# A change to a kernel

A Trainium2 kernel in Tile. Each change is traced through the code before it is run; then its result is given, and at the end why.

## The inputs

From the reference program:

~~~python
D_MODEL = 1024
BATCH = 1
SEQ = 512
DEPTH = 1
HEAD_DIM = 64
N_ATTN_HEADS = 8
N_HGRN_HEADS = 8
ATTN_WIDTH = N_ATTN_HEADS * HEAD_DIM
HGRN_WIDTH = N_HGRN_HEADS * HEAD_DIM
MIX_WIDTH = ATTN_WIDTH + HGRN_WIDTH
IN_PROJ_WIDTH = 3 * ATTN_WIDTH + 4 * HGRN_WIDTH
DILATED_CONFIGS = ((128, 1), (512, 4), (2048, 16))
ATTN_BLOCK = 128
HGRN_CHUNK = 32
N_GROUPS = 4
EXPERTS_PER_GROUP = 8
N_EXPERTS = N_GROUPS * EXPERTS_PER_GROUP
EXPERT_TOP_K = 2
D_EXPERT = 512
MOE_BLOCK = 128
EPS = 1e-6
DEPTH_2 = 2
GRID_W = 64
CTX_LEN = 256
N_EVEN = (DEPTH_2 + 1) // 2
N_ODD = DEPTH_2 // 2
D_FF = 4 * D_MODEL
N_MOD = 6
F32 = jnp.float32
MLA_HEADS = 8
MLA_NOPE = 64
MLA_ROPE = 32
MLA_V = 64
MLA_QK = MLA_NOPE + MLA_ROPE
MLA_Q_RANK = 3 * D_MODEL // 8
MLA_KV_RANK = D_MODEL // 4
ROPE_THETA = 10000.0
Q_BLOCK = 128
GLA_HEADS = 4
GLA_DK = 64
GLA_DV = 128
GLA_GATE_RANK = 16
GLA_GATE_NORM = 16.0
GLA_CHUNK = 64
GDN_HEADS = 8
GDN_DK = 64
GDN_DV = 128
GDN_CONV = 3
GDN_CHUNK = 64
def setup_inputs(seed=0):
    out = dict(first_inputs(seed))
    for name, value in second_inputs(seed + 1).items():
        if name != "x":
            out[name + "_2"] = value
    return out
def setup_inputs(seed=0):
    import zlib
    import numpy as np
    out = dict(_drawn_inputs(seed))
    spreads = {}
    factors = {'b_group': 4.838,
     'b_router': 4.939,
     'norm1_w_2': 2.678,
     'mla_q_norm_2': 8.0,
     'mla_w_uq_2': 3.189,
     'mla_kv_norm_2': 8.0,
     'gla_gate_bias_2': 8.0,
     'gla_o_norm_2': 7.632,
     'gdn_o_norm_2': 27.261,
     'norm2_w_2': 5.972}
    for name, (base, spread) in spreads.items():
        noise = np.random.default_rng([zlib.crc32(name.encode()), seed]).standard_normal(out[name].shape)
        drawn = base * np.exp(spread * noise) if base else spread * noise
        out[name] = jnp.asarray(drawn.astype(out[name].dtype))
    for name, factor in factors.items():
        out[name] = (out[name] * factor).astype(out[name].dtype)
    return out
~~~

## The kernel

This version passes the check below. Parts that the changes do not touch are left out, as marked.

~~~python
import math
from contextlib import ExitStack, contextmanager
import numpy as np
import concourse.bass as bass
import concourse.tile as tile
from concourse import mybir
F32 = mybir.dt.float32
F32R = mybir.dt.float32r
I32 = mybir.dt.int32
U32 = mybir.dt.uint32
AF = mybir.ActivationFunctionType
ALU = mybir.AluOpType
PSUM = bass.MemoryType.PSUM
AX = mybir.AxisListType
P = 128
# ... lines 16 to 57 left out
def consts_b2():
# ... lines 59 to 62 left out
    row, col = np.floor(t / 64), t % 64
# ... lines 64 to 77 left out
    same = p // 64 == f // 64
# ... lines 79 to 107 left out
class Ref:
# ... lines 109 to 115 left out
    def rearrange(self, *a, **k):
        return self._do("rearrange", a, k)
# ... lines 118 to 122 left out
    def shape(self):
# ... lines 124 to 129 left out
    def region(self):
        row = self.base.row
        p0, f0 = divmod(self.d.offset, row)
        p1, f1 = p0, f0
        for st, n in self.d.ap:
# ... lines 135 to 142 left out
    def __init__(self, make, row, tag=None, bufs=0, psum=False, dram=False, name=""):
        self._make, self.row, self.tag, self.bufs, self.psum, self.dram, self.name = make, row, tag, bufs, psum, dram, name
# ... lines 145 to 158 left out
        self.next = {}
    def tile(self, shape, dtype, name=None, tag=None, bufs=1, padded_shape=None):
        row = int(np.prod(shape[1:]))
        key = (tuple(shape), dtype)
        d = self.rec.dummies.get(key)
        if d is None:
            d = self.rec.dummies[key] = self.rec.dummy.dram_tensor(f"d{len(self.rec.dummies)}", tuple(shape), dtype, kind="Internal").ap()
        if tag is None:
            return Ref(Base(lambda _: self.pool.tile(list(shape), dtype, name=name, bufs=bufs), row, psum=self.psum, name=name), d)
        k = dict(padded_shape=padded_shape) if padded_shape is not None else {}
        def make(slot):
            if slot is None:
                slot = self.next[tag] = (self.next.get(tag, -1) + 1) % bufs
            return self.pool.tile(list(shape), dtype, name=name, tag=f"{tag}{slot}", bufs=1, **k)
        return Ref(Base(make, row, (id(self.pool), tag), bufs, self.psum, name=name), d)
# ... lines 174 to 184 left out
class Rec:
# ... lines 186 to 209 left out
    def call(self, eng, method, a, k):
# ... lines 211 to 229 left out
        mode = None
        if eng == "tensor":
            mode = tuple(32 if v <= 32 else 64 if v <= 64 else 128 for v in (a[1].shape[0], int(np.prod(a[1].shape[1:]))))
        elif eng == "gpsimd" and method != "memset" or eng == "vector" and sum(not r.base.psum for r in reads) > 1:
            mode = "port"
        if eng == "tensor":
            m, n = (int(np.prod(r.shape[1:])) for r in a[1:3])
            extra = c * (0.6 if method == "matmul" and m <= 64 and a[1].shape[0] <= 64 else 1.0)
            if method == "matmul":
                rows = n * (4 if a[1].d.dtype == F32 else 1) / 2.4 * a[1].shape[0] * min(m, 128) / 16384
# ... lines 240 to 242 left out
        if eng == "tensor" and u is not None and u.eng == "tensor" and u.key is out.base and u.cost < (600 if self.fine else 3000) and u.mode == mode:
            u.calls.append((eng, method, a, k))
# ... lines 245 to 247 left out
        else:
# ... lines 249 to 253 left out
            self.units.append(u)
# ... lines 255 to 263 left out
    def cost(self, eng, method, a, k, out, reads):
        n = int(np.prod(out.shape[1:])) if len(out.shape) > 1 else 1
        if eng == "tensor":
            if method == "transpose":
                return 55.0 + 0.43 * max(n, out.shape[0]), LAT
            kk, m = a[1].shape[0], int(np.prod(a[1].shape[1:]))
            n = int(np.prod(a[2].shape[1:]))
# ... lines 271 to 276 left out
        if method in ("dma_start", "indirect_dma_start"):
            size = min(int(np.prod(v.shape)) for v in [out] + reads[:1])
# ... lines 279 to 284 left out
        n = max([n] + [int(np.prod(r.shape[1:])) for r in reads])
# ... lines 286 to 305 left out
    def edges(self):
# ... lines 307 to 309 left out
        for u in self.units:
            u.need = [v.idx for b in u.need or () for v, _, w in b.acc if w]
            for ref, w in u.uses:
                b = ref.base
                if b.first is None:
# ... lines 315 to 317 left out
                    bases.append(b)
# ... lines 319 to 323 left out
                for v, r, vw in b.acc:
# ... lines 325 to 327 left out
                    if not (w and v is not u and reg[0] <= r[0] and r[1] <= reg[1] and reg[2] <= r[2] and r[3] <= reg[3]):
                        keep.append((v, r, vw))
                b.acc = keep
                b.acc.append((u, reg, w))
        for u in self.units:
# ... lines 333 to 336 left out
            for v, lat in u.pred.items():
                self.units[v].succ.append((u.idx, lat))
# ... lines 339 to 350 left out
    def defer(self):
# ... lines 352 to 361 left out
        for i in sorted(lazy):
# ... lines 363 to 366 left out
            while todo and not u.need:
                for s, _ in U[todo.pop()].succ:
                    if s not in seen:
                        seen.add(s)
                        if s in lazy:
                            todo.append(s)
# ... lines 373 to 376 left out
            for p in u.need or list(U[user].pred):
# ... lines 378 to 383 left out
                if v is not None and v < i and v not in u.pred:
                    u.pred[v] = 0.0
                    U[v].succ.append((i, 0.0))
    def schedule(self):
# ... lines 388 to 393 left out
        for u in U:
            u.part = (u.ph or "").split(".")[0]
            members.setdefault(u.part, []).append(u.idx)
        for b in bases:
# ... lines 398 to 400 left out
            for k, n, part in [(b.tag, b.bufs, None)] + [(k, self.caps[k], b.cap[0].split(".")[0]) for k in b.cap if k in self.caps]:
                g = groups.setdefault(k, (n, np.zeros(N + 1, np.int32), part))
                g[1][b.first:b.last + 1] += 1
                b.groups.append(g)
# ... lines 405 to 419 left out
        mode = None
# ... lines 421 to 428 left out
        def tiles(u):
            at, new = 0.0, []
            for b in u.uses.values():
                if b.live:
                    at = max(at, b.start)
                else:
                    new.append(b)
            for n, b in enumerate(new):
# ... lines 437 to 445 left out
        while len(order) < N:
            best = None
            for e in self.ENG:
# ... lines 449 to 453 left out
                while c:
# ... lines 455 to 463 left out
                    put.append((p, i))
# ... lines 465 to 495 left out
            if e == "tensor":
# ... lines 497 to 499 left out
                for g, x in enumerate(clock):
# ... lines 501 to 504 left out
                for g, x in enumerate(clock):
# ... lines 506 to 512 left out
            order.append(i)
# ... lines 514 to 571 left out
class Stream:
    def __init__(self, b, T, parts=8):
        self.b, self.T, self.sb, self.parts = b, T, b.sb, parts
        self.nc, self.c, self.I = b.nc, b.c, b.I
        self.flip, self.fresh = 0, False
        self.halves = [slice(0, T)]
    def t(self, w=None, dt=F32, name="t"):
        return self.sb.tile([P, w or self.T], dt, name=self.b.nm(name), tag="t", bufs=self.b.nt, padded_shape=[P, 512])
    def small(self, shape, dt=F32, name="s"):
        n = int(np.prod(shape[1:]))
        t = self.sb.tile([shape[0], n], dt, name=self.b.nm(name), tag="s", bufs=32, padded_shape=[P, 32])
        return t if len(shape) == 2 else t.rearrange("p (a b) -> p a b", b=shape[2])
    def blk(self, n, dt=F32, name="k", w=None):
        w = w or self.T
        per, r = 512 // w, []
# ... lines 587 to 590 left out
    def pq(self):
        return self.b.pq()
    def copy(self, out, p):
        self.flip ^= 1
        (self.nc.scalar.copy if self.flip else self.nc.vector.tensor_copy)(out, p)
    def wunit(self, ap, need, cols):
        nc, r = self.nc, []
        for o in range(0, ap.shape[1], 512):
            w = min(512, ap.shape[1] - o)
# ... lines 600 to 604 left out
            nc.scalar.copy(wh, raw)
# ... lines 606 to 613 left out
    def gemmT(self, units, xs, evict, k0=0, cols=256, halves=0):
# ... lines 615 to 617 left out
        def unit(W, ws, sl, u):
# ... lines 619 to 625 left out
            n = W.shape[0]
            nk = W.shape[2] // cols
            for j in range(n):
                if len(ws) == j:
                    ws.append(self.wunit(W[j], xh, cols))
# ... lines 631 to 647 left out
        for u in range(halves, len(units)):
            nc.fine = fresh and u == 0
            unit(units[u], ws[u], slice(0, self.T), u)
        nc.fine = False
    def project(self, units, xs, evict, first=0):
        if len(self.halves) == 1:
            return self.gemmT(units, xs, evict)
        for i, k in enumerate((first, 1 - first)):
            self.gemmT([W[k:k + 1] for W in units], xs, evict, k0=4 * k, halves=i * len(units))
    def gemmN(self, units, xs, evict):
        xh, xl = xs
        NB = self.T // P
        fresh, self.fresh = self.fresh, False
        for u, W in enumerate(units):
# ... lines 662 to 664 left out
            n = W.shape[0]
            nk = W.shape[2] // 256
# ... lines 667 to 677 left out
    def rstds(self, groups, n, heads=1):
        nc, c, T = self.nc, self.c, self.T
        ones = c["blk64"] if heads == 2 else c["ones"]
        def squares(g, sl):
# ... lines 682 to 684 left out
            for k, x in enumerate(tiles):
                q = qs[k]
                nc.scalar.activation(q, x[:, sl], AF.Square, scale=float(n) ** -0.5)
                if k == len(tiles) - 1 and k > 6:
                    add.append(q)
# ... lines 690 to 698 left out
        if len(groups) > 1:
            made = [squares(g, slice(0, T)) for g in range(len(groups))]
        def spread(g, sl=slice(0, T)):
# ... lines 702 to 704 left out
            for i, a in enumerate(sums):
# ... lines 706 to 722 left out
    def split(self, h, l, v):
        self.nc.scalar.copy(h, v)
        self.nc.vector.tensor_sub(l, v, h)
    def split_all(self, v):
        xs = self.blk(len(v), F32R, "xh"), self.blk(len(v), F32R, "xl")
        for k, a in enumerate(v):
            self.split(xs[0][k], xs[1][k], a)
        return xs
    def norm(self, x, gain, shift=None, halves=False):
# ... lines 732 to 734 left out
        for sl in self.halves if halves else [slice(0, self.T)]:
# ... lines 736 to 746 left out
class B:
    def __init__(self, tc, I, O):
        self.tc, self.nc, self.I, self.O = tc, Rec(tc), I, O
        self.es = ExitStack()
        self.n = 0
    def nm(self, s):
        self.n += 1
        return f"{s}{self.n}"
    def start(self):
        nc, tc = self.nc, self.tc
        e = self.es.enter_context
# ... lines 758 to 764 left out
    def pq(self):
        return self.ps.tile([P, 512], F32, name=self.nm("pq"), tag="pq", bufs=8)
    def consts(self, pool, g):
        t = pool.tile(list(PACKED[g][0].shape), F32, name="const_" + g)
# ... lines 769 to 771 left out
    def x_tiles(self, name, pool=None, T=512, load=None):
        r = []
        for j in range(2):
            t = (pool or self.cp).tile([P, 4, T], F32, name=self.nm(name), tag=f"x{T}{j}", bufs=1)
# ... lines 776 to 779 left out
    def mixer1(self, s, out):
        nc, tc, I, c = self.nc, self.tc, self.I, self.c
# ... lines 782 to 799 left out
        s.gemmT([W[u] for u in range(6, 12)], xs, lambda m, p: (
            nc.vector.tensor_scalar(hT[m], p, -80.0, None, op0=ALU.max) if 4 <= m < 8 else s.copy(hT[m], p)))
        s.gemmN([W[12], W[13]], xs, lambda u, t, p: s.copy(iN[t][:, u * 256:(u + 1) * 256], p))
# ... lines 803 to 807 left out
        s.gemmT([W[u] for u in range(0, 4)], xs, lambda m, p: s.copy(qkT[m], p))
        s.gemmN([W[4], W[5]], xs, lambda u, t, p: s.copy(vN[t][:, u * 256:(u + 1) * 256], p))
# ... lines 810 to 814 left out
        s.project([I["w_out"][u] for u in range(4)], mh, lambda m, p, sl=slice(None): nc.vector.tensor_add(x[m][:, sl], x[m][:, sl], p), 1)
        out += x
    def attn1(self, s, qkT, vN, ga, mix):
        nc, tc, c = self.nc, self.tc, self.c
        ao = s.blk(4, name="ao")
        for hp in range(4):
# ... lines 821 to 825 left out
            for i in range(4):
                n = (i + 1) * P
                prs, pTs = [], []
                for a in range(2):
# ... lines 830 to 845 left out
                    nc.scalar.copy(pT[:, :n], t[:, :n])
                    pTs.append(pT)
# ... lines 848 to 852 left out
            nc.scalar.copy(ao[hp], po)
# ... lines 854 to 857 left out
    def hgrn(self, s, hT, iN, lb, oml, gain, mix):
# ... lines 859 to 861 left out
        for i in range(2):
            a = s.t(name="hA")
            nc.gpsimd.memset(a, 0.0)
            Am.append(a.rearrange("p (b j) -> p b j", b=4))
        mask = c["causT32"].bitcast(U32)[:, None, :].to_broadcast([P, 4, P])
        for p in range(4):
# ... lines 868 to 892 left out
            for bk in range(4):
# ... lines 894 to 897 left out
                vm.append(v)
# ... lines 899 to 902 left out
            nc.scalar.copy(kN, kps)
# ... lines 904 to 937 left out
            nc.scalar.copy(o, po)
# ... lines 939 to 942 left out
def moe(b, s, x, fill):
    nc, tc, c, I = b.nc, b.tc, b.c, b.I
    T = 512
    V = nc.vector
# ... lines 947 to 973 left out
    def R(*shape, keep=False):
        n = int(np.prod(shape))
        if keep:
            a = b.cp.tile([P, n], F32, name=b.nm("rk"))
# ... lines 978 to 982 left out
        if len(shape) == 1:
            return a
        names = "abcd"[:len(shape)]
        return a.rearrange(f"p ({' '.join(names)}) -> p {' '.join(names)}", **dict(zip(names, shape)))
    bc = lambda a, shape: a.to_broadcast([P] + list(shape))
    L = R(4, 36)
    V.tensor_copy(L, pt[:, :144].rearrange("p (t e) -> p t e", t=4))
    for t in range(4):
        for j in range(2):
# ... lines 992 to 995 left out
            s.copy(hr, p)
# ... lines 997 to 1029 left out
    V.tensor_scalar(g1, e2, 1.0, None, op0=ALU.add)
# ... lines 1031 to 1037 left out
    A = R(4, 32)
    V.tensor_add(A, E[0], E[1])
    pr = s.pq()
    for t in range(4):
        nc.tensor.matmul(pr[:, t * 32:(t + 1) * 32], c["upper"], A[:, t], start=True, stop=t == 0)
        for u in range(t):
            nc.tensor.matmul(pr[:, t * 32:(t + 1) * 32], c["ones"], A[:, u], start=False, stop=u == t - 1)
    for t in range(4):
        nc.tensor.matmul(pr[:, 128:160], c["ones"], A[:, t], start=t == 0, stop=t == 3)
# ... lines 1047 to 1049 left out
    nb, st, inc = R(32), R(32), R(32)
# ... lines 1051 to 1053 left out
    one = R(32)
# ... lines 1055 to 1087 left out
        V.tensor_scalar(ps_, q, 64.0, 64.0, op0=ALU.mult, op1=ALU.add)
# ... lines 1089 to 1091 left out
        V.tensor_scalar(ov, rk, 64.0, None, op0=ALU.is_ge)
        V.scalar_tensor_tensor(bl, bl, 1.0, q, op0=ALU.add, op1=ALU.add)
# ... lines 1094 to 1098 left out
        row = c["row1" if i == 0 else "row2"][:, :, None]
# ... lines 1100 to 1124 left out
    def expert(nq, xix, yix, wsel):
        n = nq * 64
        m4 = lambda name, tag: b.sb.tile([P, 1024], F32, name=b.nm(name), tag=tag, bufs=2)
# ... lines 1128 to 1132 left out
        for j in range(2):
# ... lines 1134 to 1137 left out
            s.copy(xT[j], p[:, :4 * n].rearrange("p (k t) -> p k t", k=4))
        gu = [s.pq(), s.pq()]
        for w, W in enumerate((WG, WU)):
# ... lines 1141 to 1153 left out
        nc.scalar.copy(hT[:, :4 * n], p[:, :4 * n])
# ... lines 1155 to 1163 left out
        for m in range(2):
            s.copy(ys[:n, m * 512:(m + 1) * 512], y[m][:n])
# ... lines 1166 to 1184 left out
def combine(b, s, x, yd, g1, g2):
    nc, c = b.nc, b.c
    V = nc.vector
    z = []
    for t in range(4):
        for m in range(2):
# ... lines 1191 to 1195 left out
            z.append(y[0])
# ... lines 1197 to 1201 left out
class Block2:
    def __init__(self, b):
        self.b, self.nc, self.tc, self.c, self.I, self.cp = b, b.nc, b.tc, b.c, b.I, b.cp
# ... lines 1205 to 1210 left out
    def ada(self, s, l):
# ... lines 1212 to 1224 left out
        for g in range(3):
# ... lines 1226 to 1233 left out
            nc.scalar.copy(r, pp)
# ... lines 1235 to 1242 left out
        for i, nm in enumerate(("norm1", "norm2")):
            w = self.v[nm][:, 8 * l:8 * l + 8][:, :, None].to_broadcast([P, 8, 2])
            nc.vector.scalar_tensor_tensor(g[:, i], mod[:, 8 + 24 * i:16 + 24 * i], 1.0, w, op0=ALU.add, op1=ALU.mult)
        for st in range(2):
            q = {"g1": g[:, 0, :, st], "g2": g[:, 1, :, st]}
            for nm, o in (("s1", 0), ("gate1", 16), ("s2", 24), ("gate2", 40)):
                q[nm] = mod[:, o:o + 8, st]
# ... lines 1250 to 1254 left out
    def add_gated(self, x, gate):
        return lambda m, p, sl=slice(None): self.nc.vector.scalar_tensor_tensor(x[m][:, sl], p, gate[:, m:m + 1], x[m][:, sl],
                                                                                op0=ALU.mult, op1=ALU.add)
    def mlp(self, s, l, st, x, parts=None, xd=None):
        nc, I = self.nc, self.I
# ... lines 1260 to 1280 left out
        two = len(s.halves) == 2
# ... lines 1282 to 1285 left out
        for hf in parts:
            hh, hl = s.blk(n, F32R, "hh"), s.blk(n, F32R, "hl")
            def ev(m, p, sl=slice(0, s.T)):
# ... lines 1289 to 1297 left out
    def even(self, s, x, st, keep):
        nc, tc, I = self.nc, self.tc, self.I
        NB = s.T // P
# ... lines 1301 to 1304 left out
        s.gemmT([W[u] for u in range(3)], xs, lambda m, p, sl=slice(None): s.copy(cqk[m][:, sl], p), halves=len(s.halves) - 1)
        gqk = s.blk(4, name="gqk")
        s.gemmT([W[u] for u in range(3, 5)], xs, lambda m, p: s.copy(gqk[m], p))
        gv = [s.t(512, name="gv") for _ in range(NB)]
        s.gemmN([W[7], W[8]], xs, lambda u, t, p: s.copy(gv[t][:, u * 256:(u + 1) * 256], p))
        gg = s.blk(4, name="gg")
        s.gemmT([W[u] for u in range(5, 7)], xs, lambda m, p: s.copy(gg[m], p))
# ... lines 1312 to 1335 left out
    def mla(self, s, cqk, kx, ao, st, keep):
        nc, c, I, v = self.nc, self.c, self.I, self.v
        V, PE = nc.vector, nc.tensor
        T, NB = s.T, s.T // P
# ... lines 1340 to 1351 left out
        s.gemmN([I["w_uv"][u] for u in range(2)], ckv,
                           lambda u, t, p: s.copy(vN[t][:, u * 256:(u + 1) * 256], p))
        cq = s.norm(cqk[:3], v["qn"])
# ... lines 1355 to 1363 left out
        for grp in range(2):
            kT, qT = s.blk(4, name="kT"), s.blk(4, name="qT")
            def ev_k(m, p):
                for a in range(2):
                    nc.scalar.copy(kT[2 * m + a][:64], p[64 * a:64 * a + 64])
# ... lines 1369 to 1372 left out
            def ev_q(m, p):
                if not rope:
                    nc.scalar.copy(qT[m][:96], p[:96])
                    return
                nc.scalar.copy(qT[m][:64], p[:64])
# ... lines 1378 to 1381 left out
            s.gemmT([I["w_uq"][2 * grp + u] for u in range(2)], cq, ev_q)
# ... lines 1383 to 1388 left out
            for j in range(2):
                hp = 2 * grp + j
                for hf in range(T // 256):
# ... lines 1392 to 1395 left out
                    for a in range(2):
# ... lines 1397 to 1403 left out
                        for i in range(2):
                            PE.matmul(s2v[:, i], q[i], k2, start=True, stop=True)
                        V.tensor_reduce(m, s2v, AX.X, ALU.max)
                        if lat:
                            ss = [s.pq() for _ in range(2)]
                            for i in range(2):
                                PE.matmul(ss[i], q[i], kT[h][:96], start=True, stop=True)
# ... lines 1411 to 1419 left out
                        if lat:
                            for i in range(2):
                                pa.append(s.t(512, name="pa"))
# ... lines 1423 to 1429 left out
                        pr.append([(pa[i], pbv[:, i]) if lat else (pbv[:, i],) for i in range(2)])
# ... lines 1431 to 1433 left out
                    for n, (part, kb, vv) in enumerate(blocks):
                        tp = s.pq()
                        for a in range(2):
                            for i in range(2):
                                PE.transpose(tp[:, (2 * a + i) * P:(2 * a + i + 1) * P], pr[a][i][part][:, kb * P:(kb + 1) * P],
                                             c["ident"])
                        pT = s.t(512, name="pT")
                        s.copy(pT, tp)
                        for a in range(2):
                            h = 2 * hp + a
                            PE.matmul(po[64 * a:64 * a + 64, :256], vv[:, h * 64:(h + 1) * 64], pT[:, a * 256:(a + 1) * 256],
                                      start=n == 0, stop=n == len(blocks) - 1)
                    s.copy(ao[hp][:, hf * 256:(hf + 1) * 256], po[:, :256])
    def gla(self, s, gqk, gv, gg, kx, init, final, go):
        nc, c, v = self.nc, self.c, self.v
        T, NB, NC = s.T, s.T // P, s.T // 64
        V = nc.vector
        i16 = 1.0 / 16.0
        for p in range(2):
            po = [s.pq() for _ in range(2)]
            for z in range(2):
# ... lines 1455 to 1486 left out
                nc.scalar.copy(kN, kps[:, :T])
# ... lines 1488 to 1502 left out
                for i, n in enumerate(order):
# ... lines 1504 to 1513 left out
                for h in range(2):
# ... lines 1515 to 1519 left out
                    A = s.t(name="gA")
                    nc.gpsimd.memset(A, 0.0)
                    V.copy_predicated(A.rearrange("p (b j) -> p b j", j=P), mask, pa[:, :T].rearrange("p (b j) -> p b j", j=P))
                    As.append(A)
# ... lines 1524 to 1533 left out
            for h in range(2):
                nc.scalar.copy(o[h], po[h][:, :T])
            rs = s.rstds([[o[0]], [o[1]]], 128)
            for h in range(2):
                hh = 2 * p + h
                V.scalar_tensor_tensor(o[h], o[h], v["glan"], rs(h), op0=ALU.mult, op1=ALU.mult)
                self.silu(s, gg[hh])
                V.tensor_mul(o[h], o[h], gg[hh])
    def conv(self, y, p, i):
        nc = self.nc
        w = [self.v["conv"][:, 16 * t + i:16 * t + i + 1] for t in range(3)]
        nc.scalar.activation(y, p, AF.Copy, scale=w[1])
        nc.vector.scalar_tensor_tensor(y[:, 1:], p[:, :-1], w[0], y[:, 1:], op0=ALU.mult, op1=ALU.add)
        nc.vector.scalar_tensor_tensor(y[:, :-1], p[:, 1:], w[2], y[:, :-1], op0=ALU.mult, op1=ALU.add)
    def blocks(self, s, x):
# ... lines 1549 to 1555 stand in the diff
            n = 8 * NB
# ... lines 1557 to 1572 stand in the diff
        T, NB, NC = s.T, s.T // P, s.T // 64
        full = st == 0
        mod = self.mods[1, st]
        W = I["gdn_w_in"]
        xs = s.norm(x, mod["g1"], shift=mod["s1"], halves=True)
        sub = nc.sub
        lab = s.t(name="lab")
        def ev_ab(m, p, sl=slice(0, T)):
            t, u = s.t(name="ab")[:, sl], s.t(name="ab")[:, sl]
            sg, bs = c["absign"][:64], v["abb"][:64]
            nc.scalar.activation(t[:64], p[:64], AF.Abs, bias=bs, scale=sg)
            V.tensor_scalar(u[:64], p[:64], sg, bs, op0=ALU.mult, op1=ALU.add)
            nc.scalar.activation(t[:64], t[:64], AF.Exp, scale=-1.0)
# ... lines 1586 to 1596 left out
        half = [slice(0, 64), slice(64, 128)]
        chunk = lambda m, k: NC - 1 - m if k else m
        pt = s.pq()
        for m in range(NB):
            for k in range(2):
                n = chunk(m, k)
                PE.matmul(pt[half[k], m * 64:(m + 1) * 64], lab[:64, n * 64:(n + 1) * 64], c["ident"][:64, :64], start=True, stop=True)
# ... lines 1604 to 1607 left out
        for k in range(2):
            for e in range(2):
                d = k ^ e
                V.tensor_copy(la[half[k], :, 8 * e:8 * e + 8], ptv[half[k], :, 8 * d:8 * d + 8])
                nc.scalar.activation(beta[half[k], :, 8 * e:8 * e + 8], ptv[half[k], :, 32 + 8 * d:40 + 8 * d], AF.Exp)
        pc = s.pq()
        w8 = NB * 8
        for e in range(2):
            PE.matmul(pc[:, e * w8:(e + 1) * w8], c[f"cum{e}"], la[:, :, 8 * e:8 * e + 8], start=True, stop=True)
        V.tensor_copy(g.rearrange("p t (d h) -> p t d h", d=2), pc[:, :2 * w8].rearrange("p (d t h) -> p t d h", d=2, h=8))
        PE.matmul(pc[:, 128:128 + NB * 16], c["blk64"], la, start=True, stop=True)
# ... lines 1619 to 1631 left out
        for k in range(2):
            PE.matmul(pe[:, k * NB * 16:(k + 1) * NB * 16], chb[:, k], la, start=True, stop=True)
        pev = pe[:, :2 * NB * 16].rearrange("p (c b d h) -> p b c d h", c=2, d=2, h=8)
        gd = gtt[:, 384:384 + NC * 8].rearrange("p (n h) -> p n h", h=8)
        for d in range(2):
            nc.scalar.activation(gd[half[d], :NB], pev[half[d], :, d, 0], AF.Exp)
            nc.scalar.activation(gd[half[d], NB:], pev[half[d], ::-1, 1 - d, 1], AF.Exp)
# ... lines 1639 to 1649 left out
        for t in range(NB):
            pk = s.pq()
            for m in range(4):
                PE.transpose(pk[:, m * P:(m + 1) * P], kP[m][:, t * P:(t + 1) * P], c["ident"])
            s.copy(kN[t], pk)
        def inner(rhs):
            r = []
            for m in range(NB):
# ... lines 1658 to 1660 left out
                for h in range(8):
                    q, a = h // 2, h % 2
                    for k in range(2):
                        PE.matmul(pp[a][half[k], q * 64:(q + 1) * 64], kP[q][half[a], m * P + k * 64:m * P + k * 64 + 64],
                                  rhs(q, m, k)[half[a]], start=True, stop=True)
                for a in range(2):
                    s.copy(Gv[:, :, a], pp[a][:, :256].rearrange("p (q j) -> p q j", j=64))
                r.append(G.rearrange("p (h j) -> p h j", j=64))
            return r
        G = inner(lambda q, m, k: kP[q][:, m * P + k * 64:m * P + k * 64 + 64])
        b3 = lambda a, n=64: a[:, :, None].to_broadcast([P, a.shape[1], n])
        m3 = lambda a, n=P, h=8: a[:, None, :].to_broadcast([n, h, 64])
        t3 = lambda name: s.t(512, name=name).rearrange("p (h j) -> p h j", j=64)
        tx = lambda name: [s.t(512, name=name).rearrange("p (h j) -> p h j", j=P) for _ in range(2)]
        flat = lambda a: a.rearrange("p h j -> p (h j)")
        def zero(tiles):
            nc.late = True
            for t in tiles:
# ... lines 1679 to 1685 stand in the diff
            for ei, e in enumerate(es[i]):
                for m in range(NB):
                    rq = t3("rq")
                    nc.gpsimd.tensor_mul(rq, b3(la[:, m, 8 * e:8 * e + 8]), m3(c[f"gf{e}"]))
                    pd = s.pq()
                    PE.matmul(pd, c[f"cum{e}"], flat(rq), start=True, stop=True)
                    A = t3("A")
                    nc.scalar.activation(flat(A), pd, AF.Exp)
                    V.tensor_mul(A, A, G[m])
# ... lines 1695 to 1705 stand in the diff
                for d in range(2):
                    o, r = slice((2 * q + d) * ne, (2 * q + d + 1) * ne), slice(32 * q, 32 * q + 32)
                    nc.sync.dma_start((A, B_)[d][o], Ad[i][r, d * ne:(d + 1) * ne, r].rearrange("r h j -> h r j"))
                    if d:
                        nc.scalar.copy(A[o], B_[o].rearrange("p r j -> p j r"))
            Tm = z4("hT")
            nc.gpsimd.memset(Tm, 0.0)
            nc.gpsimd.memset(Tm.rearrange("p r j -> p (r j)")[:, ::33], 1.0)
            E = nc.gpsimd if i else V
            pr = s.t(256, name="hp")[:4 * ne]
            for j in range(31):
                p2 = pr[:, :(31 - j) * (j + 1)].rearrange("p (r w) -> p r w", w=j + 1)
                E.tensor_mul(p2, A[:, j + 1:, j:j + 1].to_broadcast([4 * ne, 31 - j, j + 1]),
                             Tm[:, j:j + 1, :j + 1].to_broadcast([4 * ne, 31 - j, j + 1]))
                E.tensor_sub(Tm[:, j + 1:, :j + 1], Tm[:, j + 1:, :j + 1], p2)
            nc.scalar.copy(A, Tm.rearrange("p r j -> p j r"))
# ... lines 1722 to 1751 stand in the diff
            halves(i)
        qP = QK = None
        vd = nc.dram(self.tc.dram_tile([NB, P, 1024], F32, name=f"gdnv{st}"))
        gd_ = nc.dram(self.tc.dram_tile([P, 8, 512], F32, name="gdng")) if full else None
        def queries():
            sub("q")
            qT = s.blk(4, name="qT")
            s.gemmT([W[u] for u in range(6, 8)], xs, lambda m, p: self.conv(qT[m], p, m))
            for m in range(4):
                self.silu(s, qT[m])
            rs = s.rstds([[t] for t in qT], 1, heads=2)
            for q in range(4):
# ... lines 1764 to 1767 left out
            QK.extend(inner(lambda q, m, k: qP[m][:, q, half[k]]))
        def values():
            sub("v")
            for j in range(2):
# ... lines 1772 to 1779 left out
                for t in range(NB):
                    pk = s.pq()
                    for m in range(4):
                        PE.transpose(pk[:, m * P:(m + 1) * P], vP[m][:, t * P:(t + 1) * P], c["ident"])
                    vs = s.t(512, name="vs")
                    s.copy(vs, pk)
                    nc.sync.dma_start(vd[t][:, j * 512:(j + 1) * 512], vs)
        def gates():
            sub("g")
            for u in range(8, 12):
                gg = [s.t(name="gg") for _ in range(2)]
                s.gemmT([W[u]], xs, lambda m, p: s.copy(gg[m], p))
# ... lines 1792 to 1829 left out
        def operands(m, e):
            sub("opd")
            TTx = inverse(m, e)
            dc = slice(8 * e, 8 * e + 8)
            kv = kN[m].rearrange("p (h j) -> p h j", j=64)
            kbg, ke, vb = t3("kbg"), tx("ke"), tx("vb")
            nc.gpsimd.tensor_mul(kbg, kv, b3(bg[:, m, dc]))
            for j in range(2):
                h = slice(4 * j, 4 * j + 4)
                he = slice(8 * e + 4 * j, 8 * e + 4 * j + 4)
                (V if j else nc.gpsimd).tensor_mul(ke[j].rearrange("p h (c j) -> p h c j", c=2), kv[:, h, None, :].to_broadcast([P, 4, 2, 64]),
                                                   kx[:, m, he, :, None].to_broadcast([P, 4, 2, 64]))
                nc.sync.dma_start(flat(vb[j]), vd[m][:, j * 512:(j + 1) * 512])
                V.tensor_mul(vb[j], vb[j], b3(beta[:, m, he], P))
            wx = tx("wx")
# ... lines 1845 to 1851 stand in the diff
                for d in range(2):
                    for a in range(2):
                        dst = wx[j].rearrange("p (q a) i -> p q a i", a=2)[half[d], :, a, half[d ^ e]]
                        if a:
                            V.tensor_copy(dst, pwv[half[a], 2 * j:2 * j + 2, half[d ^ e]])
                        else:
# ... lines 1858 to 1864 stand in the diff
            qx = qkx = None
            if full:
                ri = t3("ri")
                nc.gpsimd.tensor_mul(ri, b3(la[:, m, dc]), m3(c[f"gi{e}"]))
                p2 = s.pq()
                PE.matmul(p2, c[f"Q{e}"], flat(ri), start=True, stop=True)
                D = t3("D")
                nc.scalar.activation(flat(D), p2, AF.Exp)
                V.tensor_mul(D, D, QK[m])
                pe = s.pq()
                for q in range(4):
                    PE.matmul(pe[:, q * P:(q + 1) * P], hs[:16, q].rearrange("p h j -> p (h j)"), pair(gm[e][:16], m),
# ... lines 1877 to 1880 left out
                qx, qkx = tx("qx"), tx("qkx")
                zero(qx)
                for j in range(2):
                    V.tensor_mul(qkx[j].rearrange("p h (c j) -> p h c j", c=2), D[:, 4 * j:4 * j + 4, None, :].to_broadcast([P, 4, 2, 64]),
                                 c[f"gx{e}"].rearrange("p (c j) -> p c j", c=2)[:, None].to_broadcast([P, 4, 2, 64]))
                    for d in range(2):
                        for a in range(2):
                            nc.gpsimd.tensor_mul(qx[j].rearrange("p (q a) i -> p q a i", a=2)[half[d], :, a, half[d]],
                                                 qP[m][half[a], 2 * j:2 * j + 2, half[d ^ e]], egv[half[a], 2 * j:2 * j + 2, half[d ^ e]])
            return us, wx, ke, qx, qkx
        xs = [[None] * 8, [None] * 8]
        def outputs(n):
# ... lines 1893 to 1897 left out
            on, sq, gn = o[n], t3("sq"), t3("gn")
# ... lines 1899 to 1901 left out
            PE.matmul(pr, c["ones"], flat(sq), start=True, stop=True)
            s.rsqrt(r, pr, u)
            nc.gpsimd.tensor_mul(gn, on, gn)
            V.tensor_mul(flat(gn), flat(gn), r)
            on = gn
            cs = slice(n * 64, n * 64 + 64)
            for h in range(8):
                nc.scalar.copy(xs[0][h][:, cs], on[:, h])
                (V if h % 2 else nc.gpsimd).tensor_sub(xs[1][h][:, cs], on[:, h], xs[0][h][:, cs])
        def steps():
            nonlocal S
            for step in range(NC):
# ... lines 1914 to 1917 left out
                for j in range(2):
# ... lines 1919 to 1923 left out
                    for i in range(4):
                        PE.matmul(pv[:, i * P:(i + 1) * P], wx[j][:, i], S[j][:, i], start=True, stop=True)
                    V.tensor_sub(u, u, pv)
                    if not (full and last):
                        ps = s.pq()
                        for i in range(4):
                            PE.matmul(ps[:, i * P:(i + 1) * P], ke[j][:, i], uv[:, i], start=True, stop=True)
                        V.tensor_add(flat(Sn[j]), flat(Sn[j]), ps)
                    if full:
                        po = s.pq()
                        for i in range(4):
                            PE.matmul(po[:, i * P:(i + 1) * P], S[j][:, i], qx[j][:, i], start=True, stop=False)
                            PE.matmul(po[:, i * P:(i + 1) * P], uv[:, i], qkx[j][:, i], start=False, stop=True)
                        pj = po.rearrange("p (h d i) -> p h d i", d=2, i=64)
                        for d in range(2):
                            n = NC - 1 - step if d else step
                            if j == 0:
                                o[n] = t3("o")
                                if step >= NB:
                                    nc.sync.dma_start(flat(o[n]), od[n])
                            dst = o[n][:, 4 * j:4 * j + 4]
                            if step < NB:
                                nc.scalar.copy(dst, pj[:, :, d])
                                if j == 1:
                                    nc.sync.dma_start(od[n], flat(o[n]))
                            else:
                                V.tensor_add(dst, dst, pj[:, :, d])
# ... lines 1951 to 1989 left out
def prep2(inp):
# ... lines 1991 to 2019 left out
    cq, ckv, kpe, gq, gk, gv, gg, gl = (w[:, o[i]:o[i + 1]] for i in range(8))
    sw = np.arange(32).reshape(2, 2, 8)[:, ::-1].reshape(-1)
    pad = np.zeros((1024, 32), np.float32)
    r["even_w_in"] = wtile(np.concatenate([cq, ckv, kpe, kpe[:, sw], gl, pad, gq, gk, gg, gv], axis=1))
# ... lines 2024 to 2038 left out
RK = {"ada0": (7.4, 12.23), "ada1": (5.29, 9.04), "comb": (3.63, 6.4), "end": (1.5, 3.24), "evenC": (1.97, 5.86),
# ... lines 2040 to 2046 left out
      "oddL.q": (4.69, 0.99), "oddL.step": (2.6, 5.79), "oddL.v": (-1.02, 0.05), "zero": (5.62, 8.54)}
CAPS = {".xc": 68, ":x2561": 15, "ada0.ar": 153, "ada0.pq": 3, "ada0:pq": 13, "ada1.ar": 12, "ada1.aw": 10, "ada1.pq":
# ... lines 2049 to 2072 left out
      "moe.ys": 18, "moe:m4x": 11, "moe:m4y": 8, "moe:pq": 25, "oddC.G": 49, "oddC.S": 5, "oddC.TTx": 41, "oddC.Tx":
      72, "oddC.Z": 5, "oddC.ab": 2, "oddC.chb": 381, "oddC.gt": 131, "oddC.hA": 3, "oddC.hB": 3, "oddC.hT": 39,
      "oddC.hp": 21, "oddC.kN": 2, "oddC.kP": 50, "oddC.kT": 17, "oddC.kbg": 2, "oddC.ke": 22, "oddC.kx": 32,
      "oddC.lab": 10, "oddC.pq": 78, "oddC.raw": 5, "oddC.ru": 29, "oddC.s": 37, "oddC.sg": 48, "oddC.sq": 19,
      "oddC.u": 71, "oddC.vP": 2, "oddC.vT": 25, "oddC.vb": 76, "oddC.vs": 86, "oddC.wh": 90, "oddC.wl": 6, "oddC.wx":
      16, "oddC.xh": 35, "oddC.xl": 13, "oddC.y": 26, "oddC:pq": 7, "oddC:s": 7, "oddC:z4": 7, "oddL.A": 7, "oddL.Ax":
      6, "oddL.D": 61, "oddL.S": 4, "oddL.TTx": 19, "oddL.Tx": 40, "oddL.Z": 15, "oddL.ab": 47, "oddL.chb": 83,
      "oddL.eg": 23, "oddL.gT": 2, "oddL.gg": 18, "oddL.gm": 6, "oddL.gn": 2, "oddL.gt": 9, "oddL.hA": 25, "oddL.hB":
      31, "oddL.hT": 12, "oddL.hp": 8, "oddL.hs": 42, "oddL.kN": 8, "oddL.kP": 86, "oddL.kT": 4, "oddL.kbg": 32,
# ... lines 2082 to 2084 left out
      "oddL.wh": 18, "oddL.wl": 31, "oddL.xh": 19, "oddL.y": 9, "oddL:s": 14, "oddL:z4": 9, "zero.zero": 5}
ORDER = (9900, 3.991), (3500, 0.082)
AHEAD = 6
def program(tc, I, out):
# ... lines 2089 to 2098 left out
    with b.es:
# ... lines 2100 to 2115 left out
        with tc.tile_pool(name="pB", bufs=1) as pool:
            b.sb, b.nt = Pool_(nc, pool), 72
            part("zero", RK["zero"], b.consts, b.sb, "gdn")
# ... lines 2119 to 2136 left out
            part("zero", RK["zero"], bb.blocks, s, x)
# ... lines 2138 to 2151 left out
def kernel(**inputs):
# ... lines 2153 to 2157 left out
    aps = {k: nc.dram_tensor(k, v.shape, F32, kind="ExternalInput").ap() for k, v in arr.items()}
# ... lines 2159 to 2165 left out
~~~

## The check

Each version is built for the chip and then run in the instruction-level simulator with its race detector on. The run must end, and the outputs must be finite and agree with the reference within bounds. A version can fail by a data race, a semaphore race, a deadlock, NaN or inf, wrong values, a read of memory that it has not written, or a refusal by the build. The simulator fills memory that was never written with NaN and refuses most reads of bytes that still belong to an earlier tile. Tile gives a tile its slot at its first write; tiles of one tag take their slots in the order in which the code first writes them, while other ready work may be reordered; a deadlock over slots is found when the kernel is built.

## Change 1, to the kernel above

~~~diff
--- before.py
+++ after.py
@@ -1549,7 +1549,7 @@
         nc = self.nc
         self.scratch = []
         nc.late, nc.need = True, {t.base for t in x}
-        z = s.t(512, name="zero").rearrange("p (h j) -> p h j", j=P)
+        z = s.t(512, name="zero").rearrange("p (h j) -> p h j", j=64)
         nc.gpsimd.memset(z, 0.0)
         nc.late, nc.need = False, None
         for st, NB in ((0, 4), (1, 2)):
@@ -1557,16 +1557,13 @@
             es = [(0, 1)] if 4 * n <= 64 else [(0,), (1,)]
             tile = lambda nm, *w: nc.dram(self.tc.dram_tile(list(w), F32, name=f"gdn{nm}{st}"))
             Ad = [tile(f"A{i}", 64, 2 * len(e) * n, 64) for i, e in enumerate(es)]
-            Ax_ = [[tile(f"Ax{e}{m}", P, 8, P) for m in range(NB)] for e in range(2)]
-            Tx_, TTx_ = ([tile(f"{nm}{e}", P, n, P) for e in range(2)] for nm in ("Tx", "TTx"))
-            self.scratch.append((es, Ad, Ax_, Tx_, TTx_))
-        for es, Ad, Ax_, Tx_, TTx_ in self.scratch[::-1]:
+            Tx_, TTx_ = ([tile(f"{nm}{e}", P, n, 64) for e in range(2)] for nm in ("Tx", "TTx"))
+            self.scratch.append((es, Ad, Tx_, TTx_))
+        for es, Ad, Tx_, TTx_ in self.scratch[::-1]:
             for e in range(2):
-                for m in range(len(Ax_[e])):
-                    for j in range(2):
-                        h = slice(8 * m + 4 * j, 8 * m + 4 * j + 4)
-                        for a in (Ax_[e][m][:, 4 * j:4 * j + 4], Tx_[e][:, h], TTx_[e][:, h]):
-                            nc.sync.dma_start(a, z)
+                for a in (Tx_[e], TTx_[e]):
+                    for h in range(0, a.shape[1], 8):
+                        nc.sync.dma_start(a[:, h:h + 8], z)
     def odd(self, s, x, st, sd, before=None):
         nc, c, I, v = self.nc, self.c, self.I, self.v
         V, PE = nc.vector, nc.tensor
@@ -1679,7 +1676,11 @@
                 nc.gpsimd.memset(t, 0.0)
             nc.late = False
         n = 8 * NB
-        es, Ad, Ax_, Tx_, TTx_ = self.scratch[st]
+        es, Ad, Tx_, TTx_ = self.scratch[st]
+        def of_pair(a, m):
+            return a.rearrange("p (j m h) c -> p m j (h c)", j=2, h=4)[:, m]
+        def by_half(a):
+            return a.rearrange("p (j h) c -> p j (h c)", j=2)
         def halves(i):
             sub(f"inv{i}")
             ne = len(es[i]) * n
@@ -1695,11 +1696,8 @@
                     nc.gpsimd.tensor_mul(A, A, b3(beta[:, m, 8 * e:8 * e + 8]))
                     for k in range(2):
                         d = k ^ e
-                        o = d * ne + ei * n + 8 * m
-                        nc.sync.dma_start(Ad[i][:, o:o + 8], A[half[k]])
-                        a, b = (0, 32) if d else (32, 0)
-                        r = slice(64 * k + a, 64 * k + a + 32)
-                        nc.sync.dma_start(Ax_[e][m][r, :, 64 * k + b:64 * k + b + 32], A[r, :, b:b + 32])
+                        o = d * ne + ei * n
+                        nc.sync.dma_start(of_pair(Ad[i][:, o:o + n], m), by_half(A[half[k]]))
             z4 = lambda nm: self.b.sb.tile([P, 1024], F32, name=self.b.nm(nm), tag="z4", bufs=4)[:4 * ne].rearrange("p (r j) -> p r j", j=32)
             A, B_ = z4("hA"), z4("hB")
             for q in range(2):
@@ -1722,30 +1720,39 @@
             for ei, e in enumerate(es[i]):
                 for k in range(2):
                     for q in range(2):
-                        d, r = k ^ e, slice(64 * k + 32 * q, 64 * k + 32 * q + 32)
+                        d, cq = k ^ e, slice(32 * q, 32 * q + 32)
                         o = (2 * q + d) * ne + ei * n
-                        for t, dst in (((A, Tm)[1 - d], Tx_), ((A, Tm)[d], TTx_)):
-                            nc.sync.dma_start(dst[e][r, :, r].rearrange("r h j -> h r j"), t[o:o + n])
+                        nc.sync.dma_start(TTx_[e][64 * k + 32 * q:64 * k + 32 * q + 32, :, cq].rearrange("r h j -> h r j"),
+                                          (A, Tm)[d][o:o + n])
+                        for j in range(2):
+                            r0, h0 = 64 * (k ^ j) + 32 * q, j * n // 2
+                            nc.sync.dma_start(Tx_[e][r0:r0 + 32, h0:h0 + n // 2, cq].rearrange("r h j -> h r j"),
+                                              (A, Tm)[1 - d][o + h0:o + h0 + n // 2])
             sub("")
         def inverse(m, e):
             sub("inv")
-            Ax, Tx, Z, TTx = tx("Ax"), tx("Tx"), t3("Z"), tx("TTx")
-            for j in range(2):
-                h = slice(8 * m + 4 * j, 8 * m + 4 * j + 4)
-                nc.sync.dma_start(TTx[j], TTx_[e][:, h])
-                nc.sync.dma_start(Ax[j], Ax_[e][m][:, 4 * j:4 * j + 4])
-                nc.sync.dma_start(Tx[j], Tx_[e][:, h])
-            col = [(t.rearrange("p h (b j) -> p h b j", j=32)[:, :, ::3] if e else
-                    t.rearrange("p h (b j) -> p h b j", j=32)[:, :, 1:3]) for t in TTx]
-            def products(lhs, rhs):
-                p = s.pq()
-                for h in range(8):
-                    PE.matmul(p[:, h * 64:(h + 1) * 64], lhs[h // 4][:, h % 4], rhs(h), start=True, stop=True)
-                return p
-            nc.scalar.copy(flat(Z), products(Ax, lambda h: col[h // 4][:, h % 4]))
-            p2 = products(Tx, lambda h: Z[:, h]).rearrange("p (h b j) -> p h b j", b=2, j=32)
-            for j in range(2):
-                V.tensor_sub(col[j], col[j], p2[:, 4 * j:4 * j + 4])
+            Ax, Tx, TTx = t3("Ax"), t3("Tx"), t3("TTx")
+            Z = s.t(256, name="Z").rearrange("p (h j) -> p h j", j=32)
+            nc.sync.dma_start(by_half(TTx), of_pair(TTx_[e], m))
+            i = next(i for i, v in enumerate(es) if e in v)
+            for k in range(2):
+                o = (k ^ e) * len(es[i]) * n + es[i].index(e) * n
+                nc.sync.dma_start(by_half(Ax[half[k]]), of_pair(Ad[i][:, o:o + n], m))
+            nc.sync.dma_start(by_half(Tx), of_pair(Tx_[e], m))
+            col = [slice(32, 64) if k == e else slice(0, 32) for k in range(2)]
+            p1, p2 = s.pq(), s.pq()
+            for h in range(8):
+                for k in range(2):
+                    PE.matmul(p1[half[k ^ h // 4], h * 32:(h + 1) * 32], Ax[half[k], h], TTx[half[k], h, col[k]], start=True, stop=True)
+            nc.scalar.copy(flat(Z), p1[:, :256])
+            for h in range(8):
+                for k in range(2):
+                    z = half[k ^ h // 4]
+                    PE.matmul(p2[half[k], h * 32:(h + 1) * 32], Tx[z, h], Z[z, h], start=True, stop=True)
+            for k in range(2):
+                r0 = 64 * k + 32 * (k ^ e)
+                dst = TTx[r0:r0 + 32, :, col[k]]
+                V.tensor_sub(dst, dst, p2[r0:r0 + 32, :256].rearrange("p (h j) -> p h j", j=32))
             sub("opd")
             return TTx
         for i in range(len(es)):
@@ -1845,7 +1852,9 @@
             zero(wx)
             pw = s.pq()
             for h in range(8):
-                PE.matmul(pw[half[h % 2], h // 2 * P:(h // 2 + 1) * P], kbg[:, h], TTx[h // 4][:, h % 4], start=True, stop=True)
+                for k in range(2):
+                    PE.matmul(pw[half[h % 2], h // 2 * P + k * 64:h // 2 * P + k * 64 + 64], kbg[half[k], h], TTx[half[k], h],
+                              start=True, stop=True)
             pwv = pw.rearrange("p (q i) -> p q i", i=P)
             us = []
             for j in range(2):
@@ -1858,7 +1867,8 @@
                             nc.scalar.copy(dst, pwv[half[a], 2 * j:2 * j + 2, half[d ^ e]])
                 pu = s.pq()
                 for i in range(4):
-                    PE.matmul(pu[:, i * P:(i + 1) * P], TTx[j][:, i], vb[j][:, i], start=True, stop=True)
+                    for k in range(2):
+                        PE.matmul(pu[half[k], i * P:(i + 1) * P], TTx[half[k], 4 * j + i], vb[j][half[k], i], start=True, stop=True)
                 u = s.t(512, name="u")
                 nc.scalar.copy(u, pu)
                 us.append(u)
~~~

### Trace

1. The hunks, in order.
- `blocks`: `z` is viewed as [128, 8, 64]. `Ax_` is removed. `Tx_` and `TTx_` shrink to [128, n, 64] in DRAM and are zeroed eight heads per DMA.
- `odd`: new views `of_pair` and `by_half`.
- `halves`, first part: `A` is stored into `Ad[i]` in head order (j, m, h), and the `Ax_` stores are removed.
- `halves`, last part: new stores into `TTx_` and `Tx_`, where `Tx_` rows are swapped by `k ^ j`.
- `inverse`: `Ax`, `Tx` and `TTx` become [128, 8, 64] and `Z` becomes [128, 8, 32], all tag "t". `p1` and `p2` (tag "pq") are written by K=64 matmuls on partition halves.
- `operands`: `pw` and `pu` (tag "pq") are now written by K=64 matmuls, two per head.

2. Sizes. For st=0, NB=4 and n=32, so 4n=128>64, `es=[(0,),(1,)]` and ne=32. `Ad` is [64, 64, 64]. For st=1, NB=2, n=16, `es=[(0,1)]`, ne=32, and `Ad` is again [64, 64, 64].
- Zeroing: `range(0, 32, 8)` or `range(0, 16, 8)` issues DMAs of [128, 8, 64], the shape of `z`. Every byte of `Tx_` and `TTx_` is written before later use.

3. Is `Ad` fully written before `inverse` reads it? The store uses `o = d*ne + ei*n`.
- For st=0, d=0 and 1 give o=0 and 32. For st=1, (d, ei) give 0, 16, 32 and 48.
- `of_pair` for m covers heads `j*n/2 + 4m + h`. With n=32, m=0 covers 0..3 and 16..19, m=1 covers 4..7 and 20..23, and m=3 covers 12..15 and 28..31. All 64 heads are stored.
- The reload uses `o = (k ^ e)*len(es[i])*n + es[i].index(e)*n`, the same expression, so `Ax[half[k]]` receives what `A[half[k]]` stored. The shapes are [64, 2, 256] on both sides, and the SBUF side keeps partitions in dim 0.

4. Stores of the inverses. The partition index within `A[o:o+n]` is now (j, m, h), the order in which `of_pair(TTx_[e], m)` reads.
- `TTx_` rows 64k+32q, columns `cq`, give four 32×32 blocks per head over (k, q). The off-diagonal blocks keep the zeros.
- `Tx_`: for j=0, heads 0..n/2 of chunk k go to rows half k. For j=1, heads n/2..n go to rows half 1−k. Over (k, q, j) the eight destinations are disjoint.
- In `inverse`, `k ^ h // 4` parses as `k ^ (h // 4)`. That is the half where `Tx_` put chunk k for that head group, so the layouts agree.

5. Values in `inverse`. For k==e (d=0), `col` is 32..64 and `r0 = 64k`.
- The old code took the block of `A` in rows 32..64, columns 0..32. The new code uses the whole 64×64 `Ax[half[k], h]` against `TTx[..., 32:64]`, which is nonzero only in rows 32..64.
- Z rows 0..32 are the old product. Z rows 32..64 hold an extra term, which the block-diagonal `Tx` maps to `p2` rows 32..64 of that half.
- `tensor_sub` reads only `p2[r0:r0+32]`, so the extra term is dropped. The d=1 case mirrors this with `r0 = 64k+32` and columns 0..32.
- The subtraction has one SBUF and one PSUM input starting at the same partition, which VectorE accepts. `p1[:, :256]` is fully written over (h, k). The arithmetic matches the old form.

6. The row tile of each new matmul. The Trainium skill, "TensorE: Matmul & The Clock Gate", takes the row position from the SBUF start partition of the operands and the column position from the PSUM start partition. It says that matmuls in distinct row groups run concurrently. The Trainium skill, "PSUM — Partial Sum Buffer", says that different row tiles may not access one bank at the same time. It reports the collision as measured for two such writes of one tiling mode into one bank × quadrant. Tile gives two TensorE instructions queue order only. Each `s.pq()` is [128, 512] fp32, one bank. The unchanged `inner` keeps row halves apart through `pp[a]`.

7. `p1`, run by hand.
- h=0: k=0 is row 0 writing partitions 0..63, and k=1 is row 64 writing 64..127.
- h=3, k=1: row 64 writing half `1^0`, partitions 64..127.
- h=4, k=0: row 0 writing half `0^1`, partitions 64..127.
- These last two are adjacent, from different row tiles, in the same bank and quadrants 2 and 3.
- h=7 ends with row 64 writing 0..63.
- No wait between the pair appears in the printed lines, so the swap creates one conflict point per call.

8. `p2`. For h=3, k=1 the row is `z`=half 1 and the output is half 1. For h=4, k=0 the row is `z`=half 1 and the output is half 0. Quadrants 0 and 1 were last written by row 0 at h=3, k=0, two instructions earlier. For h=4, k=1, row 0 writes half 1, last written by row 64 two instructions earlier. The overlap is less direct than in `p1`, but nothing orders it.

9. `pw`. The output is `pw[half[h % 2], h//2*P + k*64 : +64]`, the operands are `kbg[half[k], h]` and `TTx[half[k], h]`.
- h=0: k=0 is row 0 writing partitions 0..63, columns 0..64. k=1 is row 64 writing partitions 0..63, columns 64..128.
- h=3: both write 64..127, columns 128..192 and 192..256.
- h=7: both write 64..127, columns 384..448 and 448..512.
- Every pair is two back-to-back matmuls from row tiles 0 and 64 into the same bank and quadrants, 64 columns each. The old matmul used K=128, a single row tile.
- Does the recorder separate them? In `call`, both have mode (64, 64) and the same `out.base`, so `u.calls.append` joins them into one unit while the unit's cost stays under its cap. Nothing printed adds a semaphore. The rest of `call` and the emission are left out. The regions are disjoint, so a region-based edge does not arise either.
- This is an unordered PSUM bank conflict, eight times per `operands` call.

10. `pu`. Row half k writes output half k, so quadrants 0 and 1 see only row 0, and quadrants 2 and 3 only row 64. They share a bank but never a quadrant, which is outside the measured collision. The values are correct because the old `TTx` was block-diagonal over chunks. All 512 columns of both halves are written before `nc.scalar.copy(u, pu)`.

11. Slots and removed waits. `inverse` holds four "t" tiles where it held seven, and still two "pq" tiles, so slot pressure falls. The removed `Ax_` DMAs guarded only `Ax_`. `Ad` gains a reader ordered after its stores as a tracked DRAM tile.

12. Weighing. Shapes, coverage and values hold, and no build refusal follows from the printed operands. The fault is TensorE writes from two row tiles into one bank × quadrant. It is met first at the h=3 to h=4 boundary in `p1`, then in `p2`, and in every pair of `pw`, on every schedule. The forecast is a PSUM bank conflict reported as a data race.

Verdict before the run: it fails with a data race (chance of passing: 17 in 100).

### Result

The version failed with a data race.

~~~text
PsumBankConflict: PSUM bank conflict (core 0): PE WRITE(pq3753_16438) and the earlier PE WRITE(pq3753_16438) both use PSUM bank 5, partitions 64-95, and nothing orders them: the earlier instruction is PE instruction #7380 and engine PE is only synchronized with PE instructions through #7340. PSUM collision: two Tensor Engine matmuls from different row tiles (stationary operands at SBUF partitions 64 and 0, tiling mode 64x64) write the same PSUM bank quadrant (partitions 64-127 and 64-127) without ordering. The PE array runs different row tiles of one tiling mode concurrently; on trn2 this is NRT error 1004 (PSUM_COLLISION) at 4 or more fp32 columns per matmul and silently wrong sums at 1-2 columns.
Prior Instruction I-16446 :  PE Matmult out=[dt.float32@pq3753_16438_set+32864:[[512, 64], [1, 32]]] in=[dt.float32@TTx3751_16428_set+32960:[[512, 64], [1, 32]], dt.float32@Ax3749_15961_set+32960:[[512, 64], [1, 64]]] start_tensor_calc=True stop_tensor_calc=True tile_size=(64, 64) tile_position=(64, 64) 
Current Instruction I-16447 :  PE Matmult out=[dt.float32@pq3753_16438_set+32896:[[512, 64], [1, 32]]] in=[dt.float32@TTx3751_16428_set+288:[[512, 64], [1, 32]], dt.float32@Ax3749_15961_set+256:[[512, 64], [1, 64]]] start_tensor_calc=True stop_tensor_calc=True tile_size=(64, 64) tile_position=(0, 64) 
~~~

## Trying a fix

Step 7's boundary is the fault: I-16446, offset 32864, is h=3, k=1, row 64; I-16447, offset 32896, is h=4, k=0, row 0; both write partitions 64-127 of pq3753. A repair needs one row tile per bank quadrant, also in steps 8 and 9.

~~~diff
--- before.py
+++ after.py
@@ -1741,17 +1741,21 @@
             nc.sync.dma_start(by_half(Tx), of_pair(Tx_[e], m))
             col = [slice(32, 64) if k == e else slice(0, 32) for k in range(2)]
-            p1, p2 = s.pq(), s.pq()
+            p1, p2 = [s.pq() for _ in range(2)], [s.pq() for _ in range(2)]
             for h in range(8):
+                j, hc = h // 4, slice(h % 4 * 32, h % 4 * 32 + 32)
                 for k in range(2):
-                    PE.matmul(p1[half[k ^ h // 4], h * 32:(h + 1) * 32], Ax[half[k], h], TTx[half[k], h, col[k]], start=True, stop=True)
-            nc.scalar.copy(flat(Z), p1[:, :256])
+                    PE.matmul(p1[j][half[k ^ j], hc], Ax[half[k], h], TTx[half[k], h, col[k]], start=True, stop=True)
+            for j in range(2):
+                nc.scalar.copy(flat(Z)[:, j * P:(j + 1) * P], p1[j][:, :P])
             for h in range(8):
+                j, hc = h // 4, slice(h % 4 * 32, h % 4 * 32 + 32)
                 for k in range(2):
-                    z = half[k ^ h // 4]
-                    PE.matmul(p2[half[k], h * 32:(h + 1) * 32], Tx[z, h], Z[z, h], start=True, stop=True)
+                    z = half[k ^ j]
+                    PE.matmul(p2[j][half[k], hc], Tx[z, h], Z[z, h], start=True, stop=True)
             for k in range(2):
                 r0 = 64 * k + 32 * (k ^ e)
-                dst = TTx[r0:r0 + 32, :, col[k]]
-                V.tensor_sub(dst, dst, p2[r0:r0 + 32, :256].rearrange("p (h j) -> p h j", j=32))
+                for j in range(2):
+                    dst = TTx[r0:r0 + 32, 4 * j:4 * j + 4, col[k]]
+                    V.tensor_sub(dst, dst, p2[j][r0:r0 + 32, :P].rearrange("p (h j) -> p h j", j=32))
             sub("opd")
             return TTx
@@ -1851,10 +1855,10 @@
             wx = tx("wx")
             zero(wx)
-            pw = s.pq()
-            for h in range(8):
-                for k in range(2):
-                    PE.matmul(pw[half[h % 2], h // 2 * P + k * 64:h // 2 * P + k * 64 + 64], kbg[half[k], h], TTx[half[k], h],
+            pw = [s.pq() for _ in range(2)]
+            for k in range(2):
+                for h in range(8):
+                    PE.matmul(pw[k][half[h % 2], h // 2 * 64:h // 2 * 64 + 64], kbg[half[k], h], TTx[half[k], h],
                               start=True, stop=True)
-            pwv = pw.rearrange("p (q i) -> p q i", i=P)
+            pwv = [t[:, :256].rearrange("p (q i) -> p q i", i=64) for t in pw]
             us = []
             for j in range(2):
@@ -1863,7 +1867,7 @@
                         dst = wx[j].rearrange("p (q a) i -> p q a i", a=2)[half[d], :, a, half[d ^ e]]
                         if a:
-                            V.tensor_copy(dst, pwv[half[a], 2 * j:2 * j + 2, half[d ^ e]])
+                            V.tensor_copy(dst, pwv[d ^ e][half[a], 2 * j:2 * j + 2])
                         else:
-                            nc.scalar.copy(dst, pwv[half[a], 2 * j:2 * j + 2, half[d ^ e]])
+                            nc.scalar.copy(dst, pwv[d ^ e][half[a], 2 * j:2 * j + 2])
                 pu = s.pq()
                 for i in range(4):
~~~

Each p1[j] and p2[j] quadrant now sees one row tile, and pw[k] sees only row tile k. pu already did. Reuse of a bank waits for the copies or subtractions that read it. The evacuated slices keep their values. The new risk is slot pressure: inverse makes four "pq" tiles and pw two, against eight slots, few of them live together. A schedule deadlock or a hidden value fault is possible but less likely than a pass. Chance of passing: 82 in 100.

The patched version passed the check.

The run confirms that the patched version passes; it was not run on a chip. The patch cures the fault: no bank quadrant of `p1[j]`, `p2[j]` or `pw[k]` is written from two row tiles, and no wait is added between matmuls. It gives up compactness: six "pq" tiles instead of three, two copies into `Z`, four subtractions. The `p2` and `pw` hunks were not tested alone. No other printed place needs mending. The try's word "needs" is too strict: a wait that orders the writes of the two row tiles would also repair the fault.

## Why change 1 failed

The rule is stated in the message and in the Trainium skill, "PSUM — Partial Sum Buffer": TensorE writes from different row tiles of one tiling mode into one bank × quadrant collide unless ordered. A chip would be harmed too. Before the change these products used K=128 matmuls, each on a single row tile, so queue order between them was enough.

The trace in hindsight. Step 7 decided it, on the rule set out in step 6. Its count of one conflict point per call is too low: at h=4, k=1, row 64 writes partitions 0..63 of `p1`, last written by row 0 at h=3, k=0, and nothing printed orders those two either. The count of eight in step 9 is low in the same way: at h=2, k=0, row 0 writes the half of `pw` that row 64 last wrote at h=0, k=1.

Step 9 rested partly on left-out lines of `call` and the emission; the message settles for `p1` that no wait separated the pair. The `p2` and `pw` conflicts of steps 8 and 9 were not run; the patched version splits `p2` by head group and `pw` by row half. The `pu` matmul of step 10, where row half equals output half, stands unchanged in the patched version. `p1[j]` and `p2[j]` likewise keep two row tiles in one bank on separate quadrants. The pass shows that the check allows this and settles nothing about the chip.

To carry over. When a matmul is split into matmuls on fewer partitions, list for each PSUM bank and quadrant which operand start partitions write it, across loop boundaries too. Writes from two row tiles into one quadrant of a bank can collide when nothing beyond queue order orders them.
